# Half-bank placement of the S5 output batches in PSUM, with a retimed schedule for the k tables, scores and heads

A Trainium2 kernel in raw Bass, reviewed for correctness before it was run.

## The reference

~~~python
import math
import jax, jax.numpy as jnp
from jax import lax
import numpy as np
D_MODEL = 2048
BATCH = 1
SEQ = 256
DEPTH = 1
CHUNK = 64
RET_WIDTH = D_MODEL // 2
RET_HEADS = 8
RET_HEAD_DIM = RET_WIDTH // RET_HEADS
SSM_WIDTH = D_MODEL - RET_WIDTH
SSM_GROUP = 16
SSM_GROUPS = SSM_WIDTH // SSM_GROUP
SSM_STATE = 64
D_FF = -(-8 * D_MODEL // (3 * 256)) * 256
IN_WIDTH = 4 * RET_WIDTH + SSM_WIDTH
ROPE_BASE = 10000.0
EPS = 1e-6
kernel_name = "hybrid_retention_s5_block"
def rmsnorm(x, g):
    xf = x.astype(jnp.float32)
    y = xf * lax.rsqrt(jnp.mean(xf * xf, axis=-1, keepdims=True) + EPS) * g.astype(jnp.float32)
    return y.astype(x.dtype)
def rope(x, pos):
    dh = x.shape[-1]
    half = dh // 2
    freqs = ROPE_BASE ** (-jnp.arange(half, dtype=jnp.float32) / half)
    ang = pos[:, None] * freqs[None, :]
    cos = jnp.cos(ang)[None, :, None, :]
    sin = jnp.sin(ang)[None, :, None, :]
    xf = x.astype(jnp.float32)
    x1, x2 = xf[..., :half], xf[..., half:]
    return jnp.concatenate([x1 * cos - x2 * sin, x2 * cos + x1 * sin], axis=-1)
def retention_group(q, k, v, g, gn_gain):
    b, s, h, dk = q.shape
    n_chunks = s // CHUNK
    hh = jnp.arange(h, dtype=jnp.float32)
    log_g = jnp.log1p(-(2.0 ** (-5.0 - hh)))
    q = q.reshape(b, n_chunks, CHUNK, h, dk)
    k = k.reshape(b, n_chunks, CHUNK, h, dk) * (dk ** -0.5)
    v = v.astype(jnp.float32).reshape(b, n_chunks, CHUNK, h, dk)
    idx = jnp.arange(CHUNK, dtype=jnp.float32)
    dist = jnp.abs(idx[:, None] - idx[None, :])
    intra_decay = jnp.exp(log_g[:, None, None] * dist)
    scores = jnp.einsum('bnqhd,bnkhd->bnhqk', q, k) * intra_decay
    intra = jnp.einsum('bnhqk,bnkhe->bnqhe', scores, v)
    k_dec = jnp.exp(log_g[None, :] * (CHUNK - 1 - idx)[:, None])
    kv = jnp.einsum('bnchd,bnche->nbhde', k * k_dec[..., None], v)
    chunk_dec = jnp.exp(log_g * CHUNK)[:, None, None]
    def step(state, kv_i):
        return state * chunk_dec + kv_i, state
    _, state_prev = lax.scan(step, jnp.zeros_like(kv[0]), kv)
    q_dec = jnp.exp(log_g[None, :] * (idx + 1.0)[:, None])
    inter = jnp.einsum('bnchd,nbhde->bnche', q * q_dec[..., None], state_prev)
    out = (intra + inter).reshape(b, s, h, dk)
    mu = jnp.mean(out, axis=-1, keepdims=True)
    var = jnp.mean(jnp.square(out - mu), axis=-1, keepdims=True)
    out = ((out - mu) * lax.rsqrt(var + EPS)).reshape(b, s, h * dk) * gn_gain.astype(jnp.float32)
    return jax.nn.silu(g.astype(jnp.float32)) * out
def s5_group(u, a_re, a_im, log_dt, b_re, b_im, c_re, c_im, d_skip, w_glu, b_glu, out_gain):
    b, s, _ = u.shape
    f32 = jnp.float32
    uf = u.astype(f32).reshape(b, s, SSM_GROUPS, SSM_GROUP)
    lam = lax.complex(a_re.astype(f32), a_im.astype(f32))
    dt = jnp.exp(log_dt.astype(f32))[:, None]
    lam_bar = jnp.exp(lam * dt)
    b_c = lax.complex(b_re.astype(f32), b_im.astype(f32))
    b_bar = ((lam_bar - 1.0) / lam)[..., None] * b_c
    bu = lax.complex(jnp.einsum('gpc,bsgc->bsgp', jnp.real(b_bar), uf),
                     jnp.einsum('gpc,bsgc->bsgp', jnp.imag(b_bar), uf))
    a = jnp.broadcast_to(lam_bar, bu.shape)
    def combine(left, right):
        a_l, b_l = left
        a_r, b_r = right
        return a_r * a_l, a_r * b_l + b_r
    _, states = lax.associative_scan(combine, (a, bu), axis=1)
    y = (jnp.einsum('gcp,bsgp->bsgc', c_re.astype(f32), jnp.real(states))
         - jnp.einsum('gcp,bsgp->bsgc', c_im.astype(f32), jnp.imag(states)))
    y = (y + d_skip.astype(f32).reshape(SSM_GROUPS, SSM_GROUP) * uf).reshape(b, s, SSM_WIDTH)
    y1 = jax.nn.gelu(y)
    y = y1 * jax.nn.sigmoid(y1 @ w_glu.astype(f32) + b_glu.astype(f32))
    return rmsnorm(y, out_gain)
def setup_inputs(seed: int = 0) -> dict:
    key = jax.random.key(seed)
    ks = jax.random.split(key, 24)
    f32 = jnp.float32
    L = DEPTH
    def nrm(k, shape, scale):
        return jax.random.normal(k, shape, f32) * scale
    def gain(k, shape):
        return 1.0 + 0.02 * jax.random.normal(k, shape, f32)
    n = jnp.arange(SSM_STATE, dtype=f32)
    return {
        "x": nrm(ks[0], (BATCH, SEQ, D_MODEL), 1.0),
        "norm_mix_g": gain(ks[1], (L, D_MODEL)),
        "w_in": nrm(ks[2], (L, D_MODEL, IN_WIDTH), D_MODEL ** -0.5),
        "ret_gn_g": gain(ks[3], (L, RET_WIDTH)),
        "ssm_a_re": -0.5 + 0.01 * nrm(ks[4], (L, SSM_GROUPS, SSM_STATE), 1.0),
        "ssm_a_im": math.pi * n + 0.01 * nrm(ks[5], (L, SSM_GROUPS, SSM_STATE), 1.0),
        "ssm_log_dt": jax.random.uniform(ks[6], (L, SSM_GROUPS), f32, math.log(1e-3), math.log(1e-1)),
        "ssm_b_re": nrm(ks[7], (L, SSM_GROUPS, SSM_STATE, SSM_GROUP), (2 * SSM_GROUP) ** -0.5),
        "ssm_b_im": nrm(ks[8], (L, SSM_GROUPS, SSM_STATE, SSM_GROUP), (2 * SSM_GROUP) ** -0.5),
        "ssm_c_re": nrm(ks[9], (L, SSM_GROUPS, SSM_GROUP, SSM_STATE), (2 * SSM_STATE) ** -0.5),
        "ssm_c_im": nrm(ks[10], (L, SSM_GROUPS, SSM_GROUP, SSM_STATE), (2 * SSM_STATE) ** -0.5),
        "ssm_d": nrm(ks[11], (L, SSM_WIDTH), 1.0),
        "ssm_w_glu": nrm(ks[12], (L, SSM_WIDTH, SSM_WIDTH), SSM_WIDTH ** -0.5),
        "ssm_b_glu": nrm(ks[13], (L, SSM_WIDTH), 0.01),
        "ssm_out_g": gain(ks[14], (L, SSM_WIDTH)),
        "w_out": nrm(ks[15], (L, D_MODEL, D_MODEL), D_MODEL ** -0.5),
        "norm_ffn_g": gain(ks[16], (L, D_MODEL)),
        "w_gate": nrm(ks[17], (L, D_MODEL, D_FF), D_MODEL ** -0.5),
        "w_up": nrm(ks[18], (L, D_MODEL, D_FF), D_MODEL ** -0.5),
        "w_down": nrm(ks[19], (L, D_FF, D_MODEL), D_FF ** -0.5),
        "norm_final_g": gain(ks[20], (D_MODEL,)),
    }
def reference(x, norm_mix_g, w_in, ret_gn_g, ssm_a_re, ssm_a_im, ssm_log_dt, ssm_b_re, ssm_b_im,
              ssm_c_re, ssm_c_im, ssm_d, ssm_w_glu, ssm_b_glu, ssm_out_g, w_out, norm_ffn_g,
              w_gate, w_up, w_down, norm_final_g):
    b, s, _ = x.shape
    pos = jnp.arange(s, dtype=jnp.float32)
    R = RET_WIDTH
    for l in range(DEPTH):
        h = rmsnorm(x, norm_mix_g[l])
        proj = h @ w_in[l]
        q = rope(proj[..., 0:R].reshape(b, s, RET_HEADS, RET_HEAD_DIM), pos)
        k = rope(proj[..., R:2 * R].reshape(b, s, RET_HEADS, RET_HEAD_DIM), pos)
        v = proj[..., 2 * R:3 * R].reshape(b, s, RET_HEADS, RET_HEAD_DIM)
        g = proj[..., 3 * R:4 * R]
        u = proj[..., 4 * R:]
        y_ret = retention_group(q, k, v, g, ret_gn_g[l])
        y_ssm = s5_group(u, ssm_a_re[l], ssm_a_im[l], ssm_log_dt[l], ssm_b_re[l], ssm_b_im[l],
                         ssm_c_re[l], ssm_c_im[l], ssm_d[l], ssm_w_glu[l], ssm_b_glu[l], ssm_out_g[l])
        mix = jnp.concatenate([y_ret, y_ssm.astype(jnp.float32)], axis=-1).astype(x.dtype)
        x = x + mix @ w_out[l]
        h = rmsnorm(x, norm_ffn_g[l])
        x = x + (jax.nn.silu(h @ w_gate[l]) * (h @ w_up[l])) @ w_down[l]
    return rmsnorm(x, norm_final_g)
_drawn_inputs = setup_inputs
def setup_inputs(seed=0):
    import zlib
    import numpy as np
    out = dict(_drawn_inputs(seed))
    spreads = {}
    factors = {'norm_mix_g': 2.801,
     'ret_gn_g': 54.652,
     'ssm_a_re': 200.0,
     'ssm_b_glu': 45.616,
     'ssm_out_g': 100.96,
     'norm_ffn_g': 18.974,
     'norm_final_g': 23.685,
     'ssm_a_im': 44.008,
     'ssm_log_dt': 45.848,
     'ssm_b_re': 61.48,
     'ssm_b_im': 60.192,
     'ssm_c_re': 60.696,
     'ssm_c_im': 61.384}
    for name, (base, spread) in spreads.items():
        noise = np.random.default_rng([zlib.crc32(name.encode()), seed]).standard_normal(out[name].shape)
        drawn = base * np.exp(spread * noise) if base else spread * noise
        out[name] = __import__('jax').numpy.asarray(drawn.astype(out[name].dtype))
    for name, factor in factors.items():
        out[name] = (out[name] * factor).astype(out[name].dtype)
    return out
~~~

## The kernel before

This version passed the check below.

Parts that the change does not touch are left out, as marked.

~~~python
from contextlib import ExitStack
import numpy as np
import concourse.bass as bass
from concourse import mybir
P = 128
D_MODEL = 2048
SEQ = 256
TOK = SEQ // P
CHUNK = 64
HEADS = 8
HEAD_DIM = 128
RET_W = D_MODEL // 2
GROUPS, STATE, CH = 64, 64, 16
D_FF = -(-8 * D_MODEL // (3 * 256)) * 256
IN_W = 5 * RET_W
KB = D_MODEL // P
NCOL = 512
EPS = 1e-6
LOC, NCH = 8, 32
KH = NCH // TOK
SEEN = SEQ + P
KPAD = 2 * LOC - 1
RAW = 4
SPL = 4
CK = 2 * NCOL
GRP = KB // 2
IN_COLS = [8, 9, 4, 5, 0, 2, 1, 3, 6, 7]
N_IN = len(IN_COLS) * GRP
N_GLU = 8
N_OUT = 16
GLU0 = N_IN
RET0 = GLU0 + N_GLU
SSM0 = RET0 + N_OUT
FFN0 = SSM0 + N_OUT
FG = D_FF // NCOL
LOOP0 = FFN0 + 2 * GRP
TURN = 3 * GRP
TAIL0 = LOOP0 + TURN * (FG - 1)
F32 = mybir.dt.float32
F32R = mybir.dt.float32r
ALU = mybir.AluOpType
ACT = mybir.ActivationFunctionType
V_MIX, V_FFN, V_BGLU, V_OUTG, V_RETG, V_SGN, V_TURN, V_COUNT = 0, 16, 32, 40, 48, 56, 58, 59
N_VEC = V_COUNT + 32
VEC_COLS = 128
PAR_COL = VEC_COLS + 2 * SEQ
X_IN = VEC_COLS + 3 * GROUPS + KB * SEQ
BG = 8
NB = GROUPS // BG
HALF = GROUPS // 2
HB = NB // 2
CBUF, TBUF = 3, 2
CL_SLOT = (0, 1, 3, 2, 0, 1, 2, 0)
CL_PRIOR = (None, None, None, None, 0, 1, 3, 4)
PARAM_AT = 9
U_TR = (12, 19)
WB_AT = (13, 15, 18, 20, 22, 24, 26, 28)
TR_AT = (15, 17, 21, 23, 25, 27, 29, 31)
V_AT = (21, 23, 25, 27, 29, 31, 33, 35)
LAST_V_AT = V_AT[-1] + 2
ANGLE_AT = (23, 27)
TURN_AT = (26, 31)
DECAYS_AT = (30, 36)
FACTOR_AT = 29
SCAN_AT = (32, 40)
BACK_AT = (35, 45)
CL_AT = (30, 36, 38, 42, 47, 50, 55, 60)
K_AT = (33, 38, 40, 44, 49, 52, 57, 62)
Y_AT = (43, 47, 49, 53, 57, 65, 67, 71)
K_BANK = (4, 5, 6, 6, 6, 6, 6, 6)
Y_BANK = (7, 7, 7, 7, 7, 6, 6, 6)
QK_AT = tuple(GRP * (gi + 1) + 3 for gi in (4, 5, 6, 7))
QK_TR = (45, 53, 65, 69)
SCORE_AT = (58, 58, 61, 62, 72, 72, 75, 76)
DECAY_AT = (62, 62, 65, 66, 76, 76, 79, 80)
DECAY_LOAD = (55, 55, 65, 66, 70, 71, 80, 81)
HEAD_AT = (61, 62, 65, 66, 75, 76, 78, 79)
STATS_AT = (67, 71, 81, 83)
NORM_AT = (81, 85)
RET_TR = (83, 85)
SG_DUE = 4 + GRP - 1 + 8 * GRP + 5
Y1T_MM = (70, 72, 74, 76)
Y1T_OUT = (74, 76, 78, 80)
Y1T_AT = (79, 84)
GLU_ORDER = ((0, 0), (1, 0), (0, 1), (1, 1), (2, 0), (2, 1), (3, 0), (3, 1))
GLU_END = (3, 4, 6, 8)
SIDE_FIRST = (GLU0 + 3, GLU0 + 4)
SIDE_FIRST_LOW = (GLU0 + 4,)
WARM = 3
SQUARES_AT = 8
LAST_ORDER = ((0, 0), (0, 1), (1, 0), (1, 1), (2, 0), (3, 0), (2, 1), (3, 1))
LAST_BANK = {2: 6, 3: 0}
OUT_PARTS = ((0, slice(0, 1024)), (0, slice(1024, 2048)),
             (1, slice(0, 512)), (1, slice(512, 1024)), (1, slice(1024, 1536)))
def build(nc, A, out):
    ctx = ExitStack()
    def sb(name, shape, dt=F32):
        return ctx.enter_context(nc.sbuf_tensor(name, shape, dt))
    def overlay(*layers):
        made, size = {}, 0
        for layer in layers:
            with ExitStack() as scope:
                for name, shape, dt in layer:
                    made[name] = scope.enter_context(nc.sbuf_tensor(name, shape, dt))
                size = max(size, sum(4 * int(np.prod(s[1:])) for _, s, _ in layer))
        sb("room_" + layers[0][0][0], [P, size // 4])
        return made
    def sem(name):
        return ctx.enter_context(nc.semaphore(name))
    with ctx:
        raw = sb("raw", [P, RAW, CK])
        w_hi = sb("w_hi", [P, SPL, CK], F32R)
        w_lo = sb("w_lo", [P, SPL, CK], F32R)
        actA_hi = sb("actA_hi", [P, 8, SEQ], F32R)
        actA_lo = sb("actA_lo", [P, 8, SEQ], F32R)
        m = overlay(
            [("actB_hi", [P, 8, SEQ], F32R), ("actB_lo", [P, 8, SEQ], F32R)],
            [("ffT_hi", [P, 4, SEQ], F32R), ("ffT_lo", [P, 4, SEQ], F32R), ("ff_act", [P, TOK, NCOL], F32)],
        )
# ... lines 120 to 132 left out
        m = overlay(
            [("v", [P, TOK, RET_W], F32), ("sg", [P, TOK, RET_W], F32)],
            [("below_uT", [P, TOK, RET_W], F32), ("uT", [P, 8, SEQ], F32)],
            [("below_cosB", [P, TOK, RET_W], F32), ("cosB", [P, HALF, NCH], F32), ("sinB", [P, HALF, NCH], F32)],
            [("below_y1", [P, TOK, RET_W], F32), ("y1", [P, 2, LOC, HB, 2, CH], F32)],
            [("x_tok", [P, TOK, D_MODEL], F32)],
            [("g_final", [P, D_MODEL], F32)],
# ... lines 140 to 142 left out
        m = overlay(
            [("below_cl_room", [P, VEC_COLS], F32), ("cl", [P, CBUF, BG, LOC + 1, CH], F32), ("k_tab", [P, TBUF, BG, P], F32),
             ("decays", [P, HALF, NCH], F32)],
            [("below_below_wb_t_room", [P, VEC_COLS], F32), ("below_wb_t", [P, BG, LOC + 1, CH], F32), ("wb_t", [P, BG, LOC, CH], F32), ("above_wb_t", [P, P], F32),
             ("wb0", [P, BG, LOC, CH], F32), ("below_wb1", [P, P], F32),
             ("wb1", [P, BG, LOC, CH], F32), ("wb2", [P, BG, LOC, CH], F32)],
            [("x_in", [P, X_IN], F32)],
            [("below_y1B_hi_room", [P, VEC_COLS], F32), ("y1B_hi", [P, 4, SEQ], F32R), ("y1B_lo", [P, 4, SEQ], F32R), ("between", [P, 8, SEQ], F32),
# ... lines 151 to 160 left out
        m = overlay(
            [("b_im", [P, GROUPS, CH], F32), ("above_b_im", [P, 2, GROUPS, CH], F32), ("b_re", [P, GROUPS + 1, CH], F32),
             ("c", [P, 2, GROUPS, CH], F32), ("pr", [P, LOC + 1, GROUPS], F32), ("pi", [P, LOC + 1, GROUPS], F32)],
            [("qs", [P, TOK, NCOL], F32), ("qr", [P, TOK, NCOL], F32), ("rot", [P, TOK, NCOL], F32)],
            [("zT", [P, 8, SEQ], F32), ("sqT", [P, 8, SEQ], F32), ("y1T", [P, 8, SEQ], F32)],
# ... lines 166 to 170 left out
        m = overlay(
            [("wbT", [P, 2, BG, P], F32)],
            [("cl_extra", [P, BG, LOC + 1, CH], F32)],
            [("dec", [P, 2, SEEN], F32), ("sT", [P, 2, SEEN], F32)],
        )
        wbT, dec, sT = (m[k] for k in ("wbT", "dec", "sT"))
        cl_slots = [cl[:, i] for i in range(CBUF)] + [m["cl_extra"][:]]
        cl_t = sb("cl_t", [P, BG, LOC + 1, CH])
        kst = sb("kst", [P, 2, 2, KPAD * CH])
        ident = sb("ident", [P, P])
# ... lines 181 to 196 left out
        ps = ctx.enter_context(nc.psum_tensor("ps", [P, 8, NCOL], F32))
        R_MIX, R_SSM, R_FFN, R_FIN = range(4)
        u_dram = nc.dram_tensor("u_scratch", (RET_W, SEQ), F32, kind="Internal").ap()
        k_dram = nc.dram_tensor("k_scratch", (NB, 2, P, KPAD * CH), F32, kind="Internal").ap()
# ... lines 201 to 212 left out
        names = (
# ... lines 214 to 216 left out
            "kpsum_free kst_ready r8_ready b_pad_ready v_mm v_free qr_ready qk_mm qk_free score_mm sT_ready head_mm out_free "
            "bn_ready rret_ready ret_ready retT_mm ret_hi ret_lo y_mm y1_ready zero_ready vt_ready vT_mm y1T_mm y1T_ready y1T_hi_ready y1T_lo_ready sig_ready "
            "zT_ready sqT_ready ssm_hi ssm_lo sq_added ssq_mm ssq_ready cols_added last_added h2_mm h2_hi h2_lo x2_sq silu_ready ff_ready "
            "ffT_mm ffT_hi_ready ffT_lo_ready fin_sq gain_done fin_ready fin1_ready last_mm"
        ).split()
        S = {n: sem(n) for n in names}
        block = ctx.enter_context(nc.Block())
        def x_cols(kb):
            first = VEC_COLS + SEQ * kb + (3 * GROUPS if kb >= 2 else 0)
            return slice(first, first + SEQ)
        def in_col(n):
            return IN_COLS[n // GRP]
        def chunk_source(n):
            if n < GLU0:
                c, k = in_col(n), 2 * (n % GRP)
                w = A["w_in"]
            elif n < RET0:
                pair, half_ = GLU_ORDER[n - GLU0]
                return A["ssm_w_glu"][4 * P * half_:4 * P * (half_ + 1), SEQ * pair:SEQ * (pair + 1)
                                      ].rearrange("(b p) n -> p b n", p=P)
            elif n < SSM0:
                c, k = (n - RET0) // 4, 2 * ((n - RET0) % 4)
                w = A["w_out"]
            elif n < FFN0:
                c, k = (n - SSM0) // 4, 8 + 2 * ((n - SSM0) % 4)
                w = A["w_out"]
            else:
                c, k = 0, 2 * ((n - FFN0) % GRP)
                w = A["w_gate"] if n < FFN0 + GRP else A["w_up"]
            return w[k * P:(k + 2) * P, c * NCOL:(c + 1) * NCOL].rearrange("(b p) n -> p b n", p=P)
        def h2(kb, part):
            if kb < 8:
                return (actA_hi, actA_lo)[part][:, kb, :]
            return (h2B_hi, h2B_lo)[part][:, kb - 8, :]
        def act_block(kb, part):
            if kb < 8:
                return (actA_hi, actA_lo)[part][:, kb, :]
            return (actB_hi, actB_lo)[part][:, kb - 8, :]
        def wide(x, k):
            return x[:, k].unsqueeze(2).to_broadcast([P, GROUPS, CH])
        def s5_group(b):
            return slice(BG * b, BG * (b + 1))
        raw2 = raw[:].rearrange("p s (b n) -> p s b n", b=2)
        raw4 = raw[:].rearrange("p s (b n) -> p s b n", b=4)
        kst_w = kst[:].rearrange("p u h (d c) -> p u h d c", c=CH)
        def state_half(h):
            at = slice(HALF * h, HALF * (h + 1))
            return state[:, at], swapped[:, at]
        def flat(x):
            return x.rearrange("p g k -> p (g k)")
        @block.sync
        def _(sp):
            def load(n, src, turn=None):
                slot = n % RAW
                if turn is not None:
                    sp.wait_ge(S["low_done"], turn * TURN + (n - RAW + 1))
                elif n >= RAW:
                    sp.wait_ge(S["low_done"], n - RAW + 1)
                glu = turn is None and GLU0 <= n < RET0
                sp.dma_start((raw4 if glu else raw2)[:, slot], src).then_inc(d_raw[slot], 16)
            def load_decay(h):
                if h < 2:
                    sp.wait_ge(S["y_mm"], 3)
                else:
                    sp.wait_ge(S["sT_ready"], h - 1)
                sp.dma_start(dec[:, h % 2], A["decay"][h]).then_inc(d_dec[h % 2], 16)
            def before(n):
                if n < KB // 2:
                    at = slice((0, PAR_COL)[n] if n < 2 else x_cols(2 * n).start, x_cols(2 * n + 1).stop)
                    sp.dma_start(x_in[:, at], A["x_in"][:, at]).then_inc(d_xT[n], 16)
                for t in range(TOK):
                    if n == 8 + 2 * t:
                        sp.dma_start(x_tok[:, t], A["x_tok"][:, t]).then_inc(d_xtok[t], 16)
                if n == 9:
                    sp.dma_start(ident[:], A["ident"]).then_inc(d_ident, 16)
                if n == 11:
                    sp.dma_start(b_re[:, 0:GROUPS], A["bc"][:, 0]).then_inc(d_b, 16)
                    sp.dma_start(b_im[:], A["bc"][:, 1]).then_inc(d_b, 16)
                if n == 17:
                    sp.dma_start(c_tab[:], A["bc"][:, 2:4]).then_inc(d_c, 16)
                if n == 19:
                    sp.dma_start(dsk[:], A["dsk"]).then_inc(d_dsk, 16)
                    sp.dma_start(eye16[:], A["eye16"]).then_inc(d_dsk, 16)
                if n == LAST_V_AT + 6:
                    sp.wait_ge(S["vT_mm"], NB)
                    sp.dma_start(rope[:], A["rope"]).then_inc(d_rope, 16)
                for h in range(HEADS):
                    if n == DECAY_LOAD[h]:
                        load_decay(h)
                if n == GLU0 + 9:
# ... lines 307 to 335 left out
        def _(act):
# ... lines 337 to 381 left out
            def side(n):
# ... lines 383 to 432 left out
                for b in range(NB):
                    if n == WB_AT[b]:
                        if b == 0:
                            act.wait_ge(d_b, 32)
                        if b >= 3:
                            act.wait_ge(S["wb_mm"], b - 2)
                        nc.scalar.activation(wb[b % 3][:, :, 0], b_re[:, s5_group(b)], ACT.Copy
                                             ).then_inc(S["wb0_ready"], 1)
                    if n == TR_AT[b] + 4:
                        act.wait_ge(S["wb_mm"], b + 1)
                        if b >= 2:
                            act.wait_ge(S["v_mm"], b - 1)
                        nc.scalar.activation(wbT[:, b % 2].rearrange("p (a g) s -> p a (g s)", a=2), ps[:, 4:6],
                                             ACT.Copy).then_inc(S["wbT_ready"], 1)
                    if n == (V_AT + (LAST_V_AT,))[b + 1] + 4:
                        act.wait_ge(S["vT_mm"], b + 1)
                        if b == 0:
                            act.wait_ge(S["zero_ready"], 1)
                        for x, to in enumerate((state, swapped)):
                            nc.scalar.activation(to[:, s5_group(b), 1:],
                                                 ps[:, 6, 2 * P * x:2 * P * (x + 1)].rearrange("p (g k) -> p g k", g=BG)
                                                 [:, :, 0:NCH - 1], ACT.Copy).then_inc(S["v_free"], 1)
                    if n == V_AT[b] + 4:
                        act.wait_ge(S["v_mm"], b + 1)
                        if b:
                            act.wait_ge(S["vT_mm"], b)
                        sums = ps[:, 7, 0:2 * P].rearrange("p (a s) -> p a s", a=2)
                        nc.scalar.activation(vt[:, :, 0:P], sums, ACT.Copy).then_inc(S["vt_ready"], 1)
                        nc.scalar.activation(vt[:, :, P:], sums[:, :, 0:STATE], ACT.Copy).then_inc(S["vt_ready"], 1)
                    if n == K_AT[b] + 4:
                        act.wait_ge(S["k_mm"], b + 1)
                        if b == 0:
                            act.wait_ge(S["const_ready"], 1)
                        if b >= 2:
                            act.wait_ge(d_kst[b % 2], 16 * (b // 2))
                        nc.scalar.activation(kst_w[:, b % 2, :, LOC - 1:], ps[:, K_BANK[b], 0:2 * P]
                                             .rearrange("p (h d c) -> p h d c", h=2, c=CH), ACT.Copy
                                             ).then_inc(S["kpsum_free"], 1)
                    if n == Y_AT[b] + 4:
                        act.wait_ge(S["y_mm"], b + 1)
                        if b == 0:
                            act.wait_ge(S["state_ready"], 2)
                        nc.scalar.activation(y1[:, b // HB, :, b % HB].rearrange("p j a c -> p a j c"),
                                             ps[:, Y_BANK[b], 0:2 * P].rearrange("p (a j c) -> p a j c", a=2, j=LOC),
                                             ACT.Gelu_apprx_tanh).then_inc(S["y1_ready"], 1)
                for h in range(2):
                    if 0 <= n - TURN_AT[h] < 4:
                        turn_table(h, n - TURN_AT[h])
                    if n == DECAYS_AT[h]:
                        if h == 0:
                            act.wait_ge(S["r8_ready"], 1)
                            act.wait_ge(S["const_ready"], 1)
                        else:
                            act.wait_ge(S["scanned"], 1)
                        nc.scalar.activation(decays[:, :, 1:], scr[:, 0, HALF * h:HALF * (h + 1)].unsqueeze(2)
                                             .to_broadcast([P, HALF, NCH - 1]), ACT.Copy
                                             ).then_inc(S["decays_ready"], 1)
                for i in range(4):
                    if n == QK_TR[i] + 4:
                        qk_evac(i)
                    if n == HEAD_AT[2 * i + 1] + 4:
                        ret_out(i)
                    if n == Y1T_OUT[i]:
                        y1T_out(i)
                for h in range(2):
                    if n == Y1T_AT[h]:
                        act.wait_ge(S["y1T_ready"], 4 * h + 4)
                        act.wait_ge(S["y_mm"], NB)
                        nc.scalar.activation(y1T_parts[h][0][:], y1T[:, 4 * h:4 * h + 4], ACT.Copy
                                             ).then_inc(S["y1T_hi_ready"], 1)
                    if n == RET_TR[h] + 4:
                        ret_high(h)
                for p in range(4):
                    if n == GLU0 + GLU_END[p] + 3:
                        glu_pair(p)
                    if p % 2 and n == GLU0 + GLU_END[p] + 4:
                        glu_half(p // 2)
                c, r = divmod(n - (SSM0 + 9), 4)
                if r == 0 and 0 <= c < 4:
                    h2_high(c)
                    x2_square(c)
            def y1T_out(r):
# ... lines 515 to 518 left out
                src = ps[:, (7, 6)[h]].rearrange("p (j q a k) -> p a j q k", j=4, q=4, a=TOK)
                dst = y1T[:, 4 * h:4 * h + 4].rearrange("p q (a j k) -> p a j q k", a=TOK, j=LOC)
                for a in range(TOK):
                    nc.scalar.activation(dst[:, a, 4 * part:4 * part + 4], src[:, a], ACT.Copy
# ... lines 523 to 604 left out
            act.wait_ge(S["rstd_fin_ready"], 2)
            at = slice(NCOL * 3, NCOL * 4)
            nc.scalar.activation(x_gain[:, 1, at], x_gain[:, 1, at], ACT.Copy, scale=rstd[:, R_FIN, 1:2]
                                 ).then_inc(S["fin1_ready"], 1)
# ... lines 609 to 611 left out
        def _(dve):
# ... lines 613 to 637 left out
            MAGIC = 12582912.0
# ... lines 639 to 644 left out
            def angles():
# ... lines 646 to 653 left out
                ts(scr[:, 4], scr[:, 10], -3.1415925, 3.1415925, ALU.max, ALU.min).then_inc(S["trig_in_ready"], 1)
                link(ts(scr[:, 11], scr[:, 10], LOC / (2 * np.pi), None, ALU.mult))
                link(ts(scr[:, 3], scr[:, 11], MAGIC, None, ALU.add))
                link(stt(scr[:, 2], scr[:, 3], -MAGIC, scr[:, 11], ALU.add, ALU.subtract))
# ... lines 658 to 705 left out
            def of_groups(x, b, n):
                return x[:, s5_group(b)].unsqueeze(2).to_broadcast([P, BG, n, CH])
            def of_powers(x, b, first, n):
                return x[:, first:first + n, s5_group(b)].rearrange("p d g -> p g d").unsqueeze(3).to_broadcast(
                    [P, BG, n, CH])
            def wb_table(b):
# ... lines 712 to 717 left out
                o, t = wb[b % 3][:, :, 1:], wb_t[:, :, 1:]
                tt(o, of_groups(b_re, b, LOC - 1), of_powers(pr, b, 1, LOC - 1), ALU.mult)
                link(tt(t, of_groups(b_im, b, LOC - 1), of_powers(pi, b, 1, LOC - 1), ALU.mult))
                tt(o, o, t, ALU.add).then_inc(S["wb_ready"], 1)
            def input_factors():
                p_r, p_i = pr[:], pi[:]
                t = cl_t[:].rearrange("p g d c -> p (g d c)").rearrange("p (x d g) -> p x d g", x=2, g=GROUPS)
                def every(x):
                    return scr[:, x].unsqueeze(1).to_broadcast([P, LOC + 1, GROUPS])
                tt(t[:, 0], p_i, every(13), ALU.mult)
                link(tt(t[:, 1], p_r, every(12), ALU.mult))
# ... lines 729 to 762 left out
            def cl_table(b):
# ... lines 764 to 772 left out
                if CL_PRIOR[b] is not None:
                    dve.wait_ge(S["y_mm"], CL_PRIOR[b] + 1)
                tt(o, of_groups(c_tab[:, 0], b, LOC + 1), of_powers(pr, b, 0, LOC + 1), ALU.mult)
                link(tt(cl_t[:], of_groups(c_tab[:, 1], b, LOC + 1), of_powers(pi, b, 0, LOC + 1), ALU.mult))
                tt(o, o, cl_t[:], ALU.add).then_inc(S["cl_ready"], 1)
            def rotate(i):
# ... lines 779 to 788 left out
                for t in range(TOK):
                    for a in range(2):
                        lo_, hi_ = slice(64 * a, 64 * a + 64), slice(64 * (1 - a), 64 * (1 - a) + 64)
                        last = tt(rot[:, t].rearrange("p (h d) -> p h d", h=4)[:, :, lo_], x[t][:, :, hi_],
                                  rope[:, t, 1, lo_].unsqueeze(1).to_broadcast([P, 4, 64]), ALU.mult)
# ... lines 794 to 882 left out
            def side(n):
# ... lines 884 to 902 left out
                for b in range(NB):
# ... lines 904 to 907 left out
                    if n == K_AT[b] + 4:
                        dve.wait_ge(S["kpsum_free"], b + 1)
                        diag = kst_w[:, b % 2, :, LOC - 1]
                        tt(diag, diag, dtmp[:, 2 * b:2 * b + 2], ALU.add).then_inc(S["kst_ready"], 1)
                for i in range(4):
                    if n == QK_AT[i]:
                        rotate(i)
                for h in range(HEADS):
                    if n == DECAY_AT[h]:
                        decayed(h)
                for p in range(4):
# ... lines 919 to 975 left out
            def add_col(col):
                at = slice(NCOL * col, NCOL * (col + 1))
                dve.wait_ge(S["pe_done"], TAIL0 + 2 * col + 2)
                dve.wait_ge(S["cols_added"], 4 * (FG - 1) + col + 5)
# ... lines 980 to 982 left out
            def gain_col(col):
                at = slice(NCOL * col, NCOL * (col + 1))
                dve.wait_ge(S["last_added"], 2 * col + 2)
                tt(x_gain[:, :, at], x2[:, :, at], g_final[:, at].unsqueeze(1).to_broadcast([P, TOK, NCOL]),
                   ALU.mult).then_inc(S["gain_done"], 1)
            def finish_part(i):
                col, t = LAST_ORDER[i]
                at = slice(NCOL * col, NCOL * (col + 1))
                dve.wait_ge(S["last_mm"], i - 3)
                if i == 4:
# ... lines 993 to 1019 left out
        def _(pool):
# ... lines 1021 to 1031 left out
            nc.gpsimd.memset(decays[:, :, 0], 0.0)
            nc.gpsimd.memset(kst_w[:, 0, :, 0:LOC - 1], 0.0)
            nc.gpsimd.memset(kst_w[:, 1, :, 0:LOC - 1], 0.0).then_inc(S["const_ready"], 1)
            link(nc.gpsimd.memset(e_tile, float(np.e)))
            pool.wait_ge(d_xT[1], 16)
# ... lines 1037 to 1046 left out
            def u_local(h):
# ... lines 1048 to 1050 left out
                pool.wait_ge(d_uTst[h], 16)
                groups = slice(HALF * h, HALF * (h + 1))
                for i in range(LOC):
                    pool.dma_start(u_loc[i * CH:(i + 1) * CH, groups],
                                   u_dram.rearrange("(g c) (i k) -> i c g k", c=CH, k=NCH)[LOC - 1 - i, :, groups]
                                   ).then_inc(d_u[h], 16)
            def swap(h):
# ... lines 1058 to 1064 left out
            def load_k(b):
# ... lines 1066 to 1068 left out
                if b >= TBUF:
                    pool.wait_ge(S["y_mm"], b - TBUF + 1)
                for i in range(LOC):
                    pool.dma_start(k_tab[i * CH:(i + 1) * CH, b % TBUF],
                                   k_dram[b].rearrange("h (q r) w -> r (h q) w", r=2 * CH)[0:CH, :, i * CH:i * CH + P]
# ... lines 1074 to 1087 left out
            for q in range(2):
# ... lines 1089 to 1092 left out
                pool.wait_ge(S["bn_ready"], q + 1)
                at = slice(8 * q, 8 * q + 8)
                link(ts(rv[:, at], mv[:, at, 1], 1.0, EPS, ALU.mult, ALU.add))
                rsqrt(rret[:, at], rv[:, at], S["rret_ready"], 8)
# ... lines 1097 to 1105 left out
            for t in range(TOK):
                one = slice(t, t + 1)
                pool.wait_ge(S["fin_sq"], 5 + 2 * t)
                link(tt(ss4[:, 1, 0, one], ss4[:, 1, 0, one], ss4[:, 1, 2, one], ALU.add))
# ... lines 1110 to 1114 left out
        def _(pe):
            mm, tr = nc.tensor.matmul, nc.tensor.transpose
            def three(o, x_hi, x_lo, h, l, first, last):
                mm(o, x_hi, h, start=first, stop=False)
                mm(o, x_hi, l, start=False, stop=False)
                return mm(o, x_lo, h, start=False, stop=last)
            def column_chunk(n, s, blocks, banks, first, last):
                for k in range(2):
                    at = slice(NCOL * k, NCOL * (k + 1))
                    hi, lo = blocks[k]
                    for t in range(TOK):
                        tok = slice(P * t, P * (t + 1))
                        ins = three(ps[:, banks + t], hi[:, tok], lo[:, tok], w_hi[:, s, at], w_lo[:, s, at],
                                    first and k == 0, last and k == 1)
                        if 2 * k + t == 3:
                            ins.then_inc(S["pe_done"], 1)
            def chunk_by_kinds(n, blocks, banks, first, last):
                s = n % SPL
                parts = [(k, t, slice(NCOL * k, NCOL * (k + 1)), slice(P * t, P * (t + 1))) for k in range(2) for t in range(TOK)]
                pe.wait_ge(S["high_done"], n + 1)
                if n < GRP:
                    pe.wait_ge(S["xh_ready"], 2 * n + 2)
                for k, t, at, tok in parts:
                    mm(ps[:, banks + t], blocks[k][0][:, tok], w_hi[:, s, at], start=first and k == 0, stop=False)
                if n < GRP:
                    pe.wait_ge(S["xl_ready"], n + 1)
# ... lines 1141 to 1154 left out
            def u_transposes(h):
# ... lines 1156 to 1161 left out
                for blk in range(4 * h, 4 * h + 4):
                    for t in range(TOK):
                        at = (blk % 2) * SEQ
                        o = ps[:, 4 + blk // 2 % 2, at:at + SEQ].rearrange("p (j a k) -> p a j k", j=LOC, a=TOK)[:, t]
                        ins = tr(o, u_tok[:, t, P * blk:P * (blk + 1)], ident[:])
                ins.then_inc(S["uT_mm"], 1)
# ... lines 1168 to 1177 left out
            def k_tables(b):
# ... lines 1179 to 1186 left out
                for g in range(BG):
                    h, q = divmod(g, 4)
                    gg = BG * b + g
                    ins = mm(ps[32 * q:32 * q + 32, K_BANK[b], P * h:P * (h + 1)],
                             b_re[:, gg:gg + 2].rearrange("p a c -> p (a c)"),
                             cl_slots[CL_SLOT[b]][:, g, 0:LOC].rearrange("p d c -> p (d c)"), start=True, stop=True)
                ins.then_inc(S["k_mm"], 1)
            def inputs_back(b):
# ... lines 1195 to 1202 left out
            def chunk_inputs(b):
                pe.wait_ge(S["wbT_ready"], b + 1)
                if b % HB == 0:
                    pe.wait_ge(d_u[b // HB], 16 * LOC)
                if b:
                    inputs_back(b - 1)
# ... lines 1209 to 1218 left out
                    pe.wait_ge(S["qk_free"], i)
                if i == 2:
                    pe.wait_ge(S["sT_ready"], 4)
                for h in range(4):
                    for t in range(TOK):
                        at = (h % 2) * SEQ + t * P
                        ins = tr(ps[:, 4 + h // 2, at:at + P], qr[:, t, P * h:P * (h + 1)], ident[:])
                ins.then_inc(S["qk_mm"], 1)
            def score(h):
                if h % 4 == 0:
                    pe.wait_ge(S["qk_free"], 2 + h // 2)
                if h >= 2:
                    pe.wait_ge(S["sT_ready"], h - 1)
                for a in range(TOK):
                    ins = mm(ps[:, 4 + h % 2, SEQ * a:SEQ + P * a], kT[:, h, P * a:P * (a + 1)], qT[:, h, P * a:],
                             start=True, stop=True)
                ins.then_inc(S["score_mm"], 1)
            def head(h):
                pe.wait_ge(S["sT_ready"], h + 1)
                if h == 0:
                    pe.wait_ge(S["proj_free"], 8)
                    pe.wait_ge(S["y1_ready"], sum(bank == 7 for bank in Y_BANK))
                elif h % 2 == 0:
                    pe.wait_ge(S["out_free"], h // 2)
                    if h == 4:
                        pe.wait_ge(S["y1T_ready"], 4)
                for t in range(TOK):
                    at = (h % 2) * SEQ + t * P
                    for a in range(t + 1):
                        block = P * (t + a)
                        ins = mm(ps[:, 7, at:at + P], sT[:, h % 2, block:block + P],
                                 v[:, a, P * h:P * (h + 1)], start=(a == 0), stop=(a == t))
                ins.then_inc(S["head_mm"], 1)
            def y_batch(b):
                pe.wait_ge(S["state_ready"], b // HB + 1)
                pe.wait_ge(d_ktab[b % TBUF], 16 * LOC * (b // TBUF + 1))
                if b:
                    pe.wait_ge(S["y1_ready"], b)
                else:
                    pe.wait_ge(S["vt_ready"], 2 * NB)
                if Y_BANK[b] == 6:
                    pe.wait_ge(S["kpsum_free"], NB)
                for a in range(2):
                    at = slice(P * a, P * (a + 1))
                    for q in range(4):
                        mm(ps[32 * q:32 * q + 32, Y_BANK[b], at], u_loc[:, BG * b + 4 * a + q],
                           k_tab[:, b % TBUF, 4 * a + q], start=True, stop=False)
                    for q in range(4):
                        ins = mm(ps[32 * q:32 * q + 32, Y_BANK[b], at], state[:, BG * b + 4 * a + q],
                                 cl_slots[CL_SLOT[b]][:, 4 * a + q, 1:].rearrange("p d c -> p (d c)"),
                                 start=False, stop=True)
                ins.then_inc(S["y_mm"], 1)
            def y1_transposes(r):
                h, part = divmod(r, 2)
                pe.wait_ge(S["y1_ready"], HB * (h + 1))
                if r == 0:
                    pe.wait_ge(S["out_free"], 2)
                if part:
                    pe.wait_ge(S["y1T_ready"], 2 * r)
                for i in range(4):
                    ins = tr(ps[:, (7, 6)[h], P * i:P * (i + 1)],
                             y1[:, h, 4 * part + i].rearrange("p b a c -> p (b a c)"), ident[:])
                ins.then_inc(S["y1T_mm"], 1)
            def ret_transposes(q):
                pe.wait_ge(S["ret_ready"], q + 1)
                if q:
                    pe.wait_ge(S["y1T_ready"], 8)
                    pe.wait_ge(S["out_free"], 4)
                else:
                    pe.wait_ge(S["sT_ready"], 8)
                for p in (2 * q, 2 * q + 1):
                    for h in range(2):
                        for t in range(TOK):
                            at = SEQ * h + P * t
                            ins = tr(ps[:, 4 + p, at:at + P], ret[:, 2 * p + h, P * t:P * (t + 1)], ident[:])
                    ins.then_inc(S["retT_mm"], 1)
            def channel_squares():
                pe.wait_ge(S["const_ready"], 1)
                pe.wait_ge(S["sq_added"], 2)
                pe.wait_ge(S["ret_lo"], 4)
# ... lines 1299 to 1321 left out
            def side(n):
# ... lines 1323 to 1327 left out
                for b in range(NB):
                    if n == TR_AT[b]:
                        wb_transposes(b)
                    if n == K_AT[b]:
                        k_tables(b)
                    if n == Y_AT[b]:
                        y_batch(b)
                if n == RET0 + SQUARES_AT:
# ... lines 1336 to 1342 left out
                for h in range(HEADS):
                    if n == HEAD_AT[h]:
                        head(h)
                    if n == SCORE_AT[h]:
                        score(h)
                for r in range(4):
                    if n == Y1T_MM[r]:
                        y1_transposes(r)
                for q in range(2):
# ... lines 1352 to 1365 left out
            for n in range(GLU0, RET0):
# ... lines 1367 to 1374 left out
                for k in range(4):
                    hi, lo = (x[:, k] for x in y1T_parts[half_])
                    for j in range(2):
                        at = slice(SEQ * k + P * j, SEQ * k + P * (j + 1))
                        o = ps[:, 2 * (pair % 2) + j, 0:SEQ]
                        first, last = half_ == 0 and k == 0, half_ == 1 and k == 3
                        mm(o, w_hi[:, n % SPL, at], hi, start=first, stop=False)
                        mm(o, w_hi[:, n % SPL, at], lo, start=False, stop=False)
                        ins = mm(o, w_lo[:, n % SPL, at], hi, start=False, stop=last)
# ... lines 1384 to 1443 left out
            for i, (col, t) in enumerate(LAST_ORDER[4:]):
                tok = slice(P * t, P * (t + 1))
                if i == 0:
                    pe.wait_ge(S["last_added"], 2)
                for k in range(4):
                    n = TAIL0 + 2 * col + k // 2
                    if t == 0 and k % 2 == 0:
                        ready(n)
                    at = slice(NCOL * (k % 2), NCOL * (k % 2 + 1))
                    ins = three(ps[:, LAST_BANK[col] + t], ffE_hi[:, k, tok], ffE_lo[:, k, tok],
                                w_hi[:, n % SPL, at], w_lo[:, n % SPL, at], k == 0, k == 3)
                ins.then_inc(S["last_mm"], 1)
SSM_ORDER = np.arange(RET_W).reshape(2, 8, 4, CH).transpose(0, 2, 1, 3).reshape(-1)
def _time_order():
    return (LOC * np.arange(NCH).reshape(TOK, 1, KH) + np.arange(LOC)[:, None]).reshape(-1)
def _constants():
    time = _time_order()
# ... lines 1461 to 1478 left out
def kernel(**inputs):
# ... lines 1480 to 1514 left out
    A = {n: nc.dram_tensor("in_" + n, x.shape, mybir.dt.from_np(x.dtype), kind="ExternalInput").ap()
         for n, x in arrays.items()}
    out = nc.dram_tensor("out", (P, TOK, D_MODEL), F32, kind="ExternalOutput").ap()
# ... lines 1518 to 1522 left out
~~~

## The change

Each S5 output batch needs only 256 of a PSUM bank's 512 columns, so consecutive batches now alternate between the two halves, chosen by `y_half(b)`. A batch then waits only for the evacuation two batches back. Batches 6 and 7 can be issued together at step 69 and evacuated together at step 73. The k-table, score, decay, head and y1-transpose steps are moved to pair up work and use the shorter chain.

~~~diff
--- before.py
+++ after.py
@@ -64,24 +64,25 @@
 FACTOR_AT = 29
 SCAN_AT = (32, 40)
 BACK_AT = (35, 45)
 CL_AT = (30, 36, 38, 42, 47, 50, 55, 60)
-K_AT = (33, 38, 40, 44, 49, 52, 57, 62)
-Y_AT = (43, 47, 49, 53, 57, 65, 67, 71)
+K_AT = (33, 38, 40, 45, 49, 53, 57, 62)
+Y_AT = (43, 47, 49, 53, 57, 65, 69, 69)
 K_BANK = (4, 5, 6, 6, 6, 6, 6, 6)
 Y_BANK = (7, 7, 7, 7, 7, 6, 6, 6)
+Y_EVAC = (1, 2, 3, 4, 5, 6, 8, 8)
 QK_AT = tuple(GRP * (gi + 1) + 3 for gi in (4, 5, 6, 7))
 QK_TR = (45, 53, 65, 69)
-SCORE_AT = (58, 58, 61, 62, 72, 72, 75, 76)
-DECAY_AT = (62, 62, 65, 66, 76, 76, 79, 80)
-DECAY_LOAD = (55, 55, 65, 66, 70, 71, 80, 81)
-HEAD_AT = (61, 62, 65, 66, 75, 76, 78, 79)
+SCORE_AT = (57, 57, 62, 62, 72, 72, 76, 76)
+DECAY_AT = (61, 61, 66, 66, 76, 76, 80, 80)
+DECAY_LOAD = (55, 55, 65, 65, 70, 70, 80, 80)
+HEAD_AT = (62, 62, 65, 65, 76, 76, 79, 79)
 STATS_AT = (67, 71, 81, 83)
 NORM_AT = (81, 85)
 RET_TR = (83, 85)
 SG_DUE = 4 + GRP - 1 + 8 * GRP + 5
-Y1T_MM = (70, 72, 74, 76)
-Y1T_OUT = (74, 76, 78, 80)
+Y1T_MM = (69, 72, 74, 76)
+Y1T_OUT = (73, 76, 78, 80)
 Y1T_AT = (79, 84)
 GLU_ORDER = ((0, 0), (1, 0), (0, 1), (1, 1), (2, 0), (2, 1), (3, 0), (3, 1))
 GLU_END = (3, 4, 6, 8)
 SIDE_FIRST = (GLU0 + 3, GLU0 + 4)
@@ -261,8 +262,10 @@
         kst_w = kst[:].rearrange("p u h (d c) -> p u h d c", c=CH)
         def state_half(h):
             at = slice(HALF * h, HALF * (h + 1))
             return state[:, at], swapped[:, at]
+        def y_half(b):
+            return slice(2 * P * (b % 2), 2 * P * (b % 2 + 1))
         def flat(x):
             return x.rearrange("p g k -> p (g k)")
         @block.sync
         def _(sp):
@@ -468,13 +471,13 @@
                         nc.scalar.activation(kst_w[:, b % 2, :, LOC - 1:], ps[:, K_BANK[b], 0:2 * P]
                                              .rearrange("p (h d c) -> p h d c", h=2, c=CH), ACT.Copy
                                              ).then_inc(S["kpsum_free"], 1)
                     if n == Y_AT[b] + 4:
-                        act.wait_ge(S["y_mm"], b + 1)
+                        act.wait_ge(S["y_mm"], Y_EVAC[b])
                         if b == 0:
                             act.wait_ge(S["state_ready"], 2)
                         nc.scalar.activation(y1[:, b // HB, :, b % HB].rearrange("p j a c -> p a j c"),
-                                             ps[:, Y_BANK[b], 0:2 * P].rearrange("p (a j c) -> p a j c", a=2, j=LOC),
+                                             ps[:, Y_BANK[b], y_half(b)].rearrange("p (a j c) -> p a j c", a=2, j=LOC),
                                              ACT.Gelu_apprx_tanh).then_inc(S["y1_ready"], 1)
                 for h in range(2):
                     if 0 <= n - TURN_AT[h] < 4:
                         turn_table(h, n - TURN_AT[h])
@@ -1251,16 +1254,17 @@
                 ins.then_inc(S["head_mm"], 1)
             def y_batch(b):
                 pe.wait_ge(S["state_ready"], b // HB + 1)
                 pe.wait_ge(d_ktab[b % TBUF], 16 * LOC * (b // TBUF + 1))
-                if b:
-                    pe.wait_ge(S["y1_ready"], b)
+                if b >= 2:
+                    pe.wait_ge(S["y1_ready"], b - 1)
                 else:
                     pe.wait_ge(S["vt_ready"], 2 * NB)
                 if Y_BANK[b] == 6:
                     pe.wait_ge(S["kpsum_free"], NB)
                 for a in range(2):
-                    at = slice(P * a, P * (a + 1))
+                    first = y_half(b).start + P * a
+                    at = slice(first, first + P)
                     for q in range(4):
                         mm(ps[32 * q:32 * q + 32, Y_BANK[b], at], u_loc[:, BG * b + 4 * a + q],
                            k_tab[:, b % TBUF, 4 * a + q], start=True, stop=False)
                     for q in range(4):
~~~

## The check

The check is the build for the chip, then a run in the instruction-level simulator with its race detector on. The run must end, and the outputs must be finite and agree with the reference within bounds. The ways it can end:

A. it passes
B. a data race: two accesses to the same memory (SBUF, PSUM or DRAM) that nothing orders, a PSUM bank conflict among them
C. a semaphore race: a wait that different increments can meet, or an increment or clear that is not ordered with a wait and can change what the wait sees
D. deadlock or hang: instructions wait on each other for ever, whether the build finds the cycle, the simulator stops, or the run times out
E. NaN or inf turns up in an output or on the way
F. wrong values: finite, but they differ from the reference by more than the check allows
G. a read of memory that was never written or still holds another tile's data, or an access out of bounds
H. the build refuses the kernel: no space, an operand or instruction that the hardware rules do not allow, or a check of the builder such as low-precision accumulation
I. the chip stops the program with an error

## The review, before the run

**PSUM banks 7 and 6 in the y batches (highest risk).** PE writes them in `y_batch`. ACT reads them in the `Gelu_apprx_tanh` evacuation at `Y_AT[b] + 4`.

Before the change, `pe.wait_ge(S["y1_ready"], b)` kept every batch behind the previous evacuation, so the two engines never held the bank together. Now batch 1 has no `y1_ready` wait, and later batches wait for `b - 1`.

By bytes this is sound. Where both batches are in one bank, batch b reuses the columns of batch b-2, and `y1_ready >= b-1` covers evacuation b-2. Batch 5 enters bank 6 behind `kpsum_free >= NB`.

By bank it is not sound. The Trainium skill's PSUM page says two engines on one bank and quadrant collide even at disjoint columns, and it asks for guarding by bank. Both halves span all four quadrants here.

- **Batches 1 and 2.** Evacuation 1 reads bank 7, columns 256:512, at ACT step 51 after `y_mm >= 2`. Batch 2 writes bank 7, columns 0:256, at PE step 49 after `y1_ready >= 1`.
  - With four split slots, ACT at step 51 should imply only that chunk 47 is done.
  - PE at step 49 should imply only that high part 49 is done.
  - The k-table load for batch 2 waits for `y_mm >= 1`. `cl_table(5)` needs `y_mm >= 2`, and `cl_table(6)` needs 4 but comes later. None of these orders the pair.
- **Batches 0 and 1.** Evacuation 0 is at ACT step 47 and is held further by `state_ready >= 2`. Batch 1 is at PE step 47 and needs `state_ready >= 1`, its k table and `vt_ready >= 16`. Nothing shown orders the pair.
- **Batches 2/3, 3/4 and 5/6.** Each gap is four steps. `SIDE_FIRST` suggests that side work normally follows the high part, so `high_done` does not cover the evacuation of the same step. For 5/6, evacuation 5 is at ACT step 69 and batch 6 at PE step 69 waits only for `y1_ready >= 5`.
- **Batches 6 and 7.** `Y_EVAC` makes evacuation 6 wait for `y_mm >= 8`, and batch 7 waits for `y1_ready >= 6`. This pair is ordered.

In practice ACT may run well ahead of PE, so the accesses may not coincide. That is timing and not an order.

**Written bits.** `start=True` in one half clears the bits of the whole bank and quadrant. Every earlier group there is already closed, and its data stays, so values are safe.

**Bank 7 after the batches.** `head(0)` waits for `y1_ready >= 5`. `y1_transposes(0)` waits for `out_free >= 2`, and `head(4)` waits for `y1T_ready >= 4`. Safe.

**Bank 6 after the batches.** `y1_transposes(2)` waits for `y1_ready >= 8`. Safe.

**Deadlock at step 69.** Batch 7 needs `y1_ready` 6, and `y1_transposes(0)` needs `out_free` 2. Both come from ACT step 69, which needs PE work only to step 65. ACT step 73 needs PE step 69. No cycle.

**Deadlock in the attention steps.**
- Heads 2 and 3 at PE 65 need decays at DVE 66. Those need scores from 62, heads 0 and 1 from 62, and the decay loads at SP 65, which wait for `sT_ready` 1 and 2 from DVE 61. No cycle.
- Heads 6 and 7 at PE 79 need DVE 80 and ACT 80, both reachable with chunk 76 done.
- Scores 0 and 1 at PE 57 need `qk_evac(1)` at ACT 57. Reachable.

**sT and dec slots.** Pairs alternate on `h % 2`. Score waits use `sT_ready >= h-1`, and loads use the same count. Safe as far as shown.

**k_tab slots.** Load 6 waits for `y_mm >= 5` and load 7 for `y_mm >= 6`, both available by PE step 65. Safe.

**Shapes and numerics.** `y_half` gives 0:256 or 256:512, each split into two 128-column groups. The arithmetic is unchanged.

The place that deserves least trust is the `y1_ready` wait in `y_batch`, first for batches 0/1 and 1/2 in bank 7.

A 0.35, B 0.56, C 0.02, D 0.04, E 0.005, F 0.01, G 0.005, H 0.005, I 0.005.

Forecast: B.

## The result

The version failed with a data race.

~~~text
PsumBankConflict: PSUM bank conflict (core 0): PE WRITE(ps) and the earlier Activation READ(ps) both use PSUM bank 7, partitions 0-31, and nothing orders them: the earlier instruction is Activation instruction #146 and engine PE is only synchronized with Activation instructions through #145. Two engines may not access one 2048-byte PSUM bank within the same 32-partition quadrant at the same time, reads included and whether or not their bytes overlap (here partitions 0-127 on Activation and 0-31 on PE): the bank is one single-ported RAM per partition and the hardware does not arbitrate. On trn2 the NEFF runs to completion and NRT reports TRAINIUM_NC_ERROR_TYPE_PSUM_COLLISION (NRT_EXEC_COMPLETED_WITH_ERR, code 1004), a colliding read can return corrupted data and a colliding Activation or DVE write is mostly dropped; measured for every pairing of a PE write, an Activation read or write and a DVE read or write in one block, clean across quadrants and across banks. Order the two with a semaphore wait, or put them on different banks. (neuron-cc's scheduler fences such pairs, in a pass concourse does not run; Tile serializes the accesses to each PSUM bank.)
Prior Instruction I-886 : ACT Activation wait:S[state_ready]>=2 out=[dt.float32@y1_set:[[2048, 128], [16, 2], [128, 8], [1, 16]]] in=[dt.float32@ps_set+3584:[[4096, 128], [1, 256]], 0, 1, 0] func=ActivationFunctionType.Gelu_apprx_tanh  update:S[y1_ready]++1
Current Instruction I-3846 :  PE Matmult wait:S[vt_ready]>=16 out=[dt.float32@ps_set+3840:[[4096, 32], [1, 128]]] in=[dt.float32@k_tab_set+1024:[[2048, 128], [1, 128]], dt.float32@u_loc_set+256:[[2048, 128], [1, 32]]] start_tensor_calc=True stop_tensor_calc=False tile_size=(128, 32) tile_position=(0, 0) 
~~~

## The repair

A later version passed the same check. Against the failing version:

~~~diff
--- before.py
+++ after.py
@@ -1249,20 +1249,20 @@
                     at = (h % 2) * SEQ + t * P
                     for a in range(t + 1):
                         block = P * (t + a)
                         ins = mm(ps[:, 7, at:at + P], sT[:, h % 2, block:block + P],
                                  v[:, a, P * h:P * (h + 1)], start=(a == 0), stop=(a == t))
                 ins.then_inc(S["head_mm"], 1)
             def y_batch(b):
                 pe.wait_ge(S["state_ready"], b // HB + 1)
                 pe.wait_ge(d_ktab[b % TBUF], 16 * LOC * (b // TBUF + 1))
-                if b >= 2:
-                    pe.wait_ge(S["y1_ready"], b - 1)
+                if b:
+                    pe.wait_ge(S["y1_ready"], b if Y_EVAC[b - 1] == b else b - 1)
                 else:
                     pe.wait_ge(S["vt_ready"], 2 * NB)
                 if Y_BANK[b] == 6:
                     pe.wait_ge(S["kpsum_free"], NB)
                 for a in range(2):
                     first = y_half(b).start + P * a
                     at = slice(first, first + P)
                     for q in range(4):
                         mm(ps[32 * q:32 * q + 32, Y_BANK[b], at], u_loc[:, BG * b + 4 * a + q],
~~~

## Why

**The fault.** The change put consecutive S5 batches in alternate halves of one PSUM bank through `y_half(b)`. It then weakened the wait in `y_batch` to match column reuse:

`if b >= 2:` / `pe.wait_ge(S["y1_ready"], b - 1)`

Under this rule batch b waits until the evacuation of batch b-2 is done, because, where both batches are in one bank, those are the columns it overwrites. Batches 0 and 1 take the else branch, which waits on `vt_ready` and not on `y1_ready`. The unit that must be kept apart is not the column range but the bank within a 32-partition quadrant, and both halves lie in the same bank.

**Reading the message.** The tensor `ps` has 8 banks of 512 columns, so offset 3584 is 7 × 512: bank 7, column 0. The Activation read covers 256 columns there and waits for `state_ready` >= 2. That is the extra wait under `if b == 0`, so it is the evacuation of batch 0.

The PE write is at offset 3840 = 3584 + 256: bank 7, columns 256 to 383, on 32 partitions. Its operands agree:
- `k_tab` offset 1024 is slot 1, group 0 (8 × 128).
- `u_loc` offset 256 is group 8, if each group holds `NCH` = 32 columns.

This is therefore batch 1's first matmul, with a = 0 and q = 0. Its printed wait, `vt_ready` >= 16, is `2 * NB` from the else branch.

In code order, PE issues batch 0 at step 43 and batch 1 at step 47. ACT evacuates batch 0 at its step 47 (`Y_AT[0] + 4`). The evacuation is Activation #146, and PE is known to be synchronized only through #145. In the earlier version `y1_ready >= 1` closed exactly that gap of one.

**The repair.** The branch becomes `if b:` with `b if Y_EVAC[b - 1] == b else b - 1`. With `Y_EVAC = (1, 2, 3, 4, 5, 6, 8, 8)`:
- b = 1 to 6: `Y_EVAC[b - 1]` equals b, so the wait is `y1_ready >= b`, which means the previous evacuation is finished.
- b = 7: `Y_EVAC[6]` is 8, so the wait is `y1_ready >= 6`. Evacuation 6 cannot start before `y_mm >= 8`, which batch 7 itself raises.

Every neighbouring pair is now ordered in one direction. This is a real wait on the reader's completion, so it cures the fault and does not merely silence the check. Batch 1 loses its explicit `vt_ready` wait, but batch 0, earlier on the same engine, already waited for 16.

Those two lines are the whole repair. The new positions in `K_AT`, `SCORE_AT`, `HEAD_AT` and the other tables, the half-bank slices and `Y_EVAC` all remain, and that version passes. After the repair only batches 6 and 7 use the two halves without an evacuation between them.

**Not settled.** The message names one conflict. Whether the pairs 1/2, 2/3, 3/4 and 5/6 were also unordered is not shown, although the repair orders them too. The message does not say what Activation #145 is or which wait gives PE that knowledge.

## On a chip

It could do harm on the chip: the Trainium skill's PSUM page reports a hardware collision error, with mostly wrong data for the colliding reader, for a TensorE write against a ScalarE read on one bank and quadrant, disjoint columns included. It bites only if the two overlap in time. The code leaves room for that, since no wait makes batch 1 follow the end of evacuation 0, but no chip run is shown.

## The review in hindsight

The forecast and the cause were right. The deciding step was the split between "By bytes this is sound" and "By bank it is not sound". The review then took the pairs one by one and looked for a wait that orders each. For batches 0 and 1 it found that "Nothing shown orders the pair", and the tool reported exactly that pair.

One sentence is weaker than the rest: "In practice ACT may run well ahead of PE, so the accesses may not coincide." For this pair the code also leaves room for the opposite, and the review's next sentence rightly says that timing is not an order. The review's own bullet notes that nothing shown orders the pair, so the reader can be the late one.

The review also discussed 1/2 before 0/1. Batch 1 is the one batch whose `y1_ready` wait was removed outright, so 0/1 was the natural place to start.

## What to carry to other kernels

When a change packs two buffers into different columns of one PSUM bank and relaxes the wait between them, check the order by bank and 32-partition quadrant, not by column range. Disjoint bytes do not make a PE write and an Activation read of one bank and quadrant safe. For each neighbouring pair, name the semaphore that puts the write after the previous read, or the read after the next write, as `Y_EVAC` does for the last two batches. Start with the first trip that loses its wait.
